# A change to a kernel

A Trainium2 kernel in Tile. Each change is traced through the code before it is run; then its result is given, and at the end why.

## The inputs

From the reference program:

~~~python
D_MODEL = 1024
BATCH = 1
SEQ = 256
DEPTH = 2
HEAD_DIM = 64
N_FOX_HEADS = 8
N_SB_HEADS = 8
N_MOBA_HEADS = 8
N_MLA_HEADS = 8
Q_BLOCK = 128
MOBA_BLOCK = 256
MOBA_TOPK = 3
MOBA_Q_CHUNK = 32
MLA_Q_LORA = 256
MLA_KV_LORA = 128
MLA_NOPE_DIM = 64
MLA_ROPE_DIM = 32
MLA_V_DIM = 64
MLA_QK_DIM = MLA_NOPE_DIM + MLA_ROPE_DIM
ROPE_BASE = 10000.0
REL_BUCKETS = 32
REL_MAX_EXACT = 16
REL_MAX_DISTANCE = 128
D_FF = ((8 * D_MODEL + 3 * 256 - 1) // (3 * 256)) * 256
RMS_EPS = 1e-6
N_EVEN = (DEPTH + 1) // 2
N_ODD = DEPTH // 2
FOX_W = N_FOX_HEADS * HEAD_DIM
SB_W = N_SB_HEADS * HEAD_DIM
MOBA_W = N_MOBA_HEADS * HEAD_DIM
EVEN_WIDTHS = (FOX_W, FOX_W, FOX_W, N_FOX_HEADS, SB_W, SB_W, SB_W)
ODD_WIDTHS = (MOBA_W, MOBA_W, MOBA_W, MLA_Q_LORA, MLA_KV_LORA, MLA_ROPE_DIM)
EVEN_IN = sum(EVEN_WIDTHS)
ODD_IN = sum(ODD_WIDTHS)
EVEN_MIX = FOX_W + SB_W
ODD_MIX = MOBA_W + N_MLA_HEADS * MLA_V_DIM
kernel_name = "hybrid_fox_stickbreak_moba_mla_trunk"
~~~

The reference program's inputs, by name, type and shape:

~~~text
x: float32 [1, 256, 1024]
ffn_norm: float32 [2, 1024]
ffn_w_gate_up: float32 [2, 1024, 5632]
ffn_w_down: float32 [2, 2816, 1024]
rel_bias: float32 [8, 32]
ev_norm: float32 [1, 1024]
ev_w_in: float32 [1, 1024, 3080]
ev_forget_bias: float32 [1, 8]
ev_fox_q_norm: float32 [1, 64]
ev_fox_k_norm: float32 [1, 64]
ev_w_out: float32 [1, 1024, 1024]
od_norm: float32 [1, 1024]
od_w_in: float32 [1, 1024, 1952]
od_moba_q_norm: float32 [1, 64]
od_moba_k_norm: float32 [1, 64]
od_mla_q_a_norm: float32 [1, 256]
od_mla_w_q_b: float32 [1, 256, 768]
od_mla_kv_a_norm: float32 [1, 128]
od_mla_w_kv_b: float32 [1, 128, 1024]
od_mla_q_norm: float32 [1, 96]
od_mla_k_norm: float32 [1, 96]
od_w_out: float32 [1, 1024, 1024]
~~~

## The kernel

This version passes the check below. Parts that the changes do not touch are left out, as marked.

~~~python
import heapq
import math
from contextlib import ExitStack
import numpy as np
import concourse.bass as bass
import concourse.tile as tile
from concourse import mybir
from concourse._compat import with_exitstack
from concourse.masks import make_identity
F32 = mybir.dt.float32
R32 = mybir.dt.float32r
AF = mybir.ActivationFunctionType
OP = mybir.AluOpType
AX = mybir.AxisListType
P = 128
# ... lines 16 to 23 left out
def bcast(ap, dim, n):
    shape = list(ap.shape)
    shape[dim] = n
    return ap.to_broadcast(shape)
class Flow:
    def __init__(self):
        self.clk = 0.0
        self.heap = []
        self.seq = 0
        self.flags = set()
        self.start(iter(()), 0.0)
    def at(self, dt, fn):
        self.seq += 1
        heapq.heappush(self.heap, (self.clk + dt, self.seq, fn))
    def fire(self):
        while self.heap and self.heap[0][0] <= self.clk:
# ... lines 40 to 42 left out
    def unit(self):
        t = self.clk
        r = next(self.filler, None)
        self.used += self.clk - t
        self.fire()
        return r is not None and r
    def pull(self, ns):
        self.goal = max(self.goal, self.used - 1500) + ns
        while self.used < self.goal:
            if not self.unit():
                self.clk += self.goal - self.used
                self.used = self.goal
                self.fire()
    def need(self, flag):
        while flag not in self.flags:
            if not self.unit():
                assert self.heap, flag
                self.clk = max(self.clk, self.heap[0][0])
                self.fire()
# ... lines 62 to 68 left out
    def finish(self):
        while self.heap:
            self.clk = max(self.clk, self.heap[0][0])
            self.fire()
class Ordered:
    def __init__(self, tc, engine):
        self.tc, self.engine, self.on, self.last = tc, engine, False, None
    def __getattr__(self, name):
        f = getattr(self.engine, name)
        def issue(*a, **k):
            if self.last is None:
# ... lines 80 to 87 left out
class Weights:
# ... lines 89 to 97 left out
    def add_load(self, src, row0, total, kts, col0, ncols, beside=None):
        self.loads.append(dict(src=src, ap=[[total, P], [P * total, kts], [1, ncols]],
                               off=row0 * total + col0, kts=kts, ncols=ncols, raw=None, last=None,
                               beside=beside, more=False))
        if beside is not None:
            self.loads[beside]["more"] = True
        return len(self.loads) - 1
    def unit(self, *shape):
        self.units.append(dict(shape=shape, n=math.prod(shape), hi=None))
        return len(self.units) - 1
    def cut(self, u, pieces):
        for q, (ld, ks, cs, dst) in enumerate(pieces):
            self.pieces.append((u, q / len(pieces), ld, ks, cs, dst))
            self.loads[ld]["last"] = len(self.pieces) - 1
    def add(self, src, row0, total, kts, col0, ncols, parts=1):
        n = kts // parts
        lds = [self.add_load(src, row0 + i * n * P, total, n, col0, ncols) for i in range(parts)]
        u = self.unit(kts, ncols)
        step, wide = max(1, min(kts, self.PIECE // ncols)), min(ncols, self.PIECE)
        cuts = [(slice(k, min(kts, k + step)), slice(c, c + wide))
                for c in range(0, ncols, wide) for k in range(0, kts, step)]
        self.cut(u, [(lds[ks.start // n], slice(ks.start % n, (ks.stop - 1) % n + 1), cs, (ks, cs))
                     for ks, cs in cuts])
        return u
    def add_first(self, src, total, col0, ncols, extra0, extra):
        first = self.add_load(src, 0, total, 2, col0, ncols)
        x = self.add_load(src, 0, total, KT, extra0, extra)
        for k0 in (0, 4):
            if k0:
                first = self.add_load(src, k0 * P, total, 2, col0, ncols)
            lds = [first, self.add_load(src, (k0 + 2) * P, total, 2, col0, ncols, first)]
            two = (slice(0, 4), slice(ncols, ncols + extra))
            self.cut(self.unit(4, ncols + extra),
                     [(x, slice(k0, k0 + 4), slice(0, extra), two)]
# ... lines 132 to 134 left out
    def add_gate_up(self, src, row0, total, pair, dff):
        lds = [self.add_load(src, row0, total, KT, i * dff + pair * 256, 256) for i in range(2)]
        res = []
        for j in range(2):
            u = self.unit(2, KT, P)
            self.cut(u, [(lds[i], slice(0, KT), slice(j * P, j * P + P), (i,)) for i in range(2)])
            res.append(u)
        return res
    def load(self):
# ... lines 144 to 150 left out
        if ld["beside"] is not None:
            raw, n0 = self.loads[ld["beside"]]["tile"], n
# ... lines 153 to 155 left out
            raw = self.raw_pool.tile([P, 2048], F32, name=f"raw{i}", tag="raw", bufs=self.RAW)
        ld["tile"] = raw
        v = raw[:, n0:n0 + n].rearrange("p (k n) -> p k n", n=ld["ncols"])
        src = ld["src"]
        self.nc.sync.dma_start(v, bass.AP(tensor=src.tensor, offset=src.offset + ld["off"], ap=ld["ap"]))
        ld["raw"] = v
    def view(self, un, t):
        t = t[:, :un["n"]]
        if len(un["shape"]) == 2:
            return t.rearrange("p (k n) -> p k n", n=un["shape"][1])
        return t.rearrange("p (i k n) -> p i k n", i=2, k=KT)
    def parts(self, i):
        u, _, l, ks, cs, dst = self.pieces[i]
        un, ld = self.units[u], self.loads[l]
        if un["hi"] is None:
            for t in ("hi", "lo"):
                un[t] = self.split_pool.tile([P, 2048], R32, name=f"w{t}{u}", tag=f"w{t}", bufs=3)
        at = (slice(None),) + dst
        return ld["raw"][:, ks, cs], self.view(un, un["hi"])[at], self.view(un, un["lo"])[at], ld
    def high(self):
        src, hi, lo, ld = self.parts(self.next_hi)
        self.next_hi += 1
        self.act.activation(hi, src, AF.Copy)
    def low(self):
# ... lines 180 to 182 left out
        src, hi, lo, ld = self.parts(i)
        self.next_lo += 1
        self.dve.tensor_tensor(lo, src, hi.bitcast(F32), OP.subtract)
        if ld["last"] == i and not ld["more"]:
            self.load()
    def pos(self, p):
        at = lambda i: self.pieces[i][0] + self.pieces[i][1] if i < len(self.pieces) else 1e9
        while at(self.next_hi) <= p + self.AHEAD:
            self.high()
        while at(self.next_lo) <= p + self.AHEAD - self.LAG:
# ... lines 193 to 201 left out
def trunk_kernel(ctx: ExitStack, tc: tile.TileContext, x, ffn_norm, w_gate_up, w_down, rel_bias,
# ... lines 203 to 207 left out
    const = ctx.enter_context(tc.tile_pool(name="const", bufs=1))
    xpool = ctx.enter_context(tc.tile_pool(name="xpool", bufs=2))
    wraw = ctx.enter_context(tc.tile_pool(name="wraw", bufs=4))
    wsp = ctx.enter_context(tc.tile_pool(name="wsp", bufs=3))
    actp = ctx.enter_context(tc.tile_pool(name="actp", bufs=2))
    small = ctx.enter_context(tc.tile_pool(name="small", bufs=2))
    psA = ctx.enter_context(tc.tile_pool(name="psA", bufs=4, space=bass.MemoryType.PSUM))
    psB = ctx.enter_context(tc.tile_pool(name="psB", bufs=4, space=bass.MemoryType.PSUM))
    dram = ctx.enter_context(tc.tile_pool(name="dram", bufs=1, space=bass.MemoryType.DRAM))
    fl = Flow()
    act, dve, pe, pool = (Ordered(tc, e) for e in (nc.scalar, nc.vector, nc.tensor, nc.gpsimd))
    W = Weights(nc, act, dve, wraw, wsp)
    uid = [0]
    BOOST = 400
    WARM, WARM2 = 6, 2
    def urgent(fn):
        def f(*a, **k):
            with tc.high_priority(offset=BOOST):
                return fn(*a, **k)
        return f
    def pinned(fn):
        def f(*a, **k):
            with tc.issue_after(fl.last):
                return fn(*a, **k)
        return f
    def nm(s):
        uid[0] += 1
        return f"{s}{uid[0]}"
    accs, read = [], set()
    def acc():
        if len(accs) >= 4:
            fl.force(lambda: id(accs[-4]) in read)
        accs.append(psA.tile([P, 512], F32, name=nm("acc"), tag="acc"))
        return accs[-1]
    def freed(*a):
        for t in a:
            read.add(id(t))
    def ps():
        return psB.tile([P, 512], F32, name=nm("ps"), tag="ps")
    def sm(n):
        return small.tile([P, n], F32, name=nm("sm"), tag=f"sm{n}", bufs=8)
    def dap(src, offset, ap):
        return bass.AP(tensor=src.tensor, offset=src.offset + offset, ap=ap)
    def rsqrt(v, n, o=None):
        ln, y, t, t2 = sm(n), sm(n), sm(n), sm(n)
        o = sm(n) if o is None else o
        with tc.issue_after(table[0].ins):
            act.activation(ln, v, AF.Ln)
        act.activation(y, ln, AF.Exp, scale=-0.5)
        dve.scalar_tensor_tensor(t, v, -0.5, y, OP.mult, OP.mult)
# ... lines 258 to 269 stand in the diff
        mm(o, sl, mh, False, stop)
    def tr(o, i, idn):
        fl.last = pe.transpose(o, i, idn).ins
        fl.clk += 107
    EVW = 6 * 512 + 8
    ODW = 3 * 512 + 256 + 128 + 32
    wid = {}
    ev_in = lambda c0, n: W.add(ev_w_in, 0, EVW, KT, c0, n)
    od_in = lambda c0, n: W.add(od_w_in, 0, ODW, KT, c0, n)
    def plan_ffn(layer):
        for pair in range(FT // 2):
            for j, u in enumerate(W.add_gate_up(w_gate_up, layer * D, 2 * DFF, pair, DFF)):
                wid["gu", layer, 2 * pair + j] = u
        for nh in range(2):
            for c in range(6):
                wid["dn", layer, nh, c] = W.add(w_down, layer * DFF + c * 512, D, min(4, FT - 4 * c), nh * 512, 512)
    def plan_out(w, layer, order):
        for g in order:
            wid["out", layer, g] = W.add(w, g * 256, D, 2, 0, D)
    wid["v0"] = W.add_first(ev_w_in, EVW, 1024, 256, 1536, 8)
    wid["q0"], wid["k0"] = W.add(ev_w_in, 0, EVW, KT, 0, 256, 2), ev_in(512, 256)
    for i, n in enumerate("qkv"):
        wid[n + "1"] = ev_in(i * 512 + 256, 256)
    for g in range(2):
        for i, n in enumerate("qkv"):
            wid[n + str(2 + g)] = ev_in(1544 + i * 512 + g * 256, 256)
    plan_out(ev_w_out, 0, range(4))
    plan_ffn(0)
    wid["lat"] = [W.add(od_w_in, i * 4 * P, ODW, 4, 1536, 416) for i in range(2)]
    for i, n in enumerate("qkv"):
        wid["m" + n + "0"] = od_in(i * 512, 256)
    def plan_mla(g):
        wid["qb", g] = W.add(od_mla_w_q_b, 0, 768, 2, g * 384, 384)
        wid["kvb", g] = W.add(od_mla_w_kv_b, 0, 1024, 1, g * 512, 512)
    plan_mla(0)
    for i, n in enumerate("qkv"):
        wid["m" + n + "1"] = od_in(i * 512 + 256, 256)
    plan_mla(1)
    ORDER1 = (0, 2, 1, 3)
    plan_out(od_w_out, 1, ORDER1)
    plan_ffn(1)
    att_pool = tc.tile_pool(name="att0", bufs=2)
    att = att_pool.__enter__()
    wz = att.tile([P, P], F32, name="wz", bufs=1)
# ... lines 314 to 318 left out
        for tok in range(2):
            xt[tok][half] = xpool.tile([P, 512], F32, name=nm("x"), tag=f"x{tok}{half}")
    def load_x(c0, n):
        for tok in range(2):
# ... lines 323 to 331 left out
    fb8 = att.tile([P, 8], F32, name="fb8", bufs=1)
    nc.sync.dma_start(fb8, dap(ev_forget_bias, 0, [[0, P], [1, 8]]))
    for _ in range(W.RAW - 2):
# ... lines 335 to 340 left out
    pe.on = True
    def warm(n):
        for _ in range(n):
            mm(spare[:, :P], wz, wz, True, True)
# ... lines 345 to 359 left out
    for i in range(2):
# ... lines 361 to 363 left out
        keep.append(t)
    p_ = ps()
    tr(p_[:, :KT], gr_ev, ident[:KT, :KT])
    g_ev = const.tile([P, KT], F32, name="g_ev")
    dve.on = True
# ... lines 369 to 376 left out
    def gain_rows():
        for r0, src, n in ((0, ffn_norm, 16), (16, od_norm, 8), (24, od_mla_q_a_norm, 2), (26, od_mla_kv_a_norm, 1)):
            pool.dma_start(grow[r0:r0 + n], dap(src, 0, [[P, n], [1, P]]))
        for i, src in enumerate((ev_fox_q_norm, ev_fox_k_norm, od_moba_q_norm, od_moba_k_norm)):
            pool.dma_start(grow[27 + i:28 + i].rearrange("p (a n) -> p a n", a=2),
                           dap(src, 0, [[0, 1], [0, 2], [1, 64]]))
        for i, src in enumerate((od_mla_q_norm, od_mla_k_norm)):
            pool.dma_start(grow[31 + i:32 + i, :64], dap(src, 0, [[0, 1], [1, 64]]))
    def gains():
        p_ = ps()
        tr(p_[:, :64], grow, ident[:64, :64])
        dve.tensor_copy(gcol, p_[:, :64])
        for i, dim in enumerate((64, 64, 96)):
            dve.scalar_tensor_tensor(gqk[:, i:i + 1], gcol[:, 27 + 2 * i:28 + 2 * i], float(dim) ** -0.5,
                                     gcol[:, 28 + 2 * i:29 + 2 * i], OP.mult, OP.mult)
    class XT:
# ... lines 393 to 399 left out
        def transposes(self, q):
            p_ = ps()
# ... lines 402 to 410 left out
        def high(self, kt, p_):
            self.h[kt] = actp.tile([P, 256], R32, name=nm("xh"), tag=f"xh{kt}")
            act.activation(self.h[kt], p_, AF.Identity, scale=self.gain[:, kt:kt + 1])
        def low(self, kt, p_):
            self.l[kt] = actp.tile([P, 256], R32, name=nm("xl"), tag=f"xl{kt}")
# ... lines 416 to 430 left out
            else:
                rsqrt(rs[:, 4:6], 2, rs[:, 0:2])
        @pinned
        @urgent
        def row_bc(self):
            p_ = ps()
            for tok in range(2):
                tr(p_[:, tok * P:tok * P + P], self.rs[:, tok:tok + 1].to_broadcast([P, P]), ident)
            self.rbc = small.tile([P, 256], F32, name=nm("rbc"), tag="rbc")
            dve.tensor_copy(self.rbc, p_[:, :256])
    class Proj:
        def __init__(self, name, X, feat=False):
            self.u, self.X, self.feat = wid[name], X, feat
            self.n = W.units[self.u]["shape"][1]
            self.a = None
        def kts(self, k0, k1):
            wh, wl = W.use(self.u)
            if self.a is None:
                self.a = acc()
            X, n, a = self.X, self.n, self.a
            for kt in range(k0, k1):
                for i in range(2):
                    st, sp = kt == 0 and i == 0, kt == KT - 1 and i == 1
                    if self.feat:
                        mm3(a[:, i * 256:i * 256 + 256], wh[:, kt, i * P:i * P + P], wl[:, kt, i * P:i * P + P],
                            X.h[kt], X.l[kt], st, sp)
                    else:
                        mm3(a[:, i * n:i * n + n], X.h[kt][:, i * P:i * P + P], X.l[kt][:, i * P:i * P + P],
                            wh[:, kt, :], wl[:, kt, :], st, sp)
                W.pos(self.u + (kt + 1) / KT)
                yield True
    def bmul(o, a, r, shape):
        dve.tensor_tensor(o, a, r.to_broadcast(shape), OP.mult)
    def featT(src, gain):
        p_ = ps()
        for pr in range(2):
            for tok in range(2):
                tr(p_[:, pr * 256 + tok * P:pr * 256 + tok * P + P], src[:, tok, pr * P:pr * P + P], ident)
        t = att.tile([P, 2, 256], F32, name=nm("fT"), tag="kT" if gain is None else "qT")
        tf = t.rearrange("p a b -> p (a b)")
        if gain is None:
            dve.tensor_copy(tf, p_)
# ... lines 473 to 493 stand in the diff
            self.g, self.OT = g, OT
            self.V = self.O = None
# ... lines 496 to 507 stand in the diff
            w = self.w[h]
            pt = ps()
            for b in range(3):
                tr(pt[:, b * P:b * P + P], w[:, b * P:b * P + P], ident)
            wt = att.tile([P, 384], F32, name=nm("wt"), tag="wt")
            act.activation(wt, pt[:, :384], AF.Copy)
# ... lines 514 to 526 stand in the diff
            for pr in range(2):
                h = actp.tile([P, 256], R32, name=nm("oh"), tag=f"xh{2 * self.g + pr}")
                act.activation(h, self.O[:, pr * 256:pr * 256 + 256], AF.Copy)
                hs.append(h)
            for pr in range(2):
                kt = 2 * self.g + pr
                l = actp.tile([P, 256], R32, name=nm("ol"), tag=f"xl{kt}")
                dve.tensor_tensor(l, self.O[:, pr * 256:pr * 256 + 256], hs[pr].bitcast(F32), OP.subtract)
                self.OT[kt] = (hs[pr], l)
# ... lines 536 to 547 stand in the diff
            @urgent
            def exps():
                act.activation(pm[:, 0:P], lg[:, 0:P], AF.Exp, bias=mx[:, 0:1], scale=-1.0,
                               accum_out=l[:, 0:1])
                act.activation(pm[:, P:384], lg[:, P:384], AF.Exp, bias=mx[:, 1:2], scale=-1.0,
                               accum_out=l[:, 1:2])
            @urgent
            def scaled():
                dve.reciprocal(rl, l)
                dve.tensor_scalar(pm[:, 0:P], pm[:, 0:P], rl[:, 0:1], None, op0=OP.mult)
                dve.tensor_scalar(pm[:, P:384], pm[:, P:384], rl[:, 1:2], None, op0=OP.mult)
                fl.flags.add(("w", self, h))
            fl.at(1700, exps)
            fl.at(2000, scaled)
            self.w[h] = pm
        def normed(self, pq, pk, rs, r2, gain):
            self.gain = gain
            self.qk = [None, None]
            g4 = lambda t: t.rearrange("p (t h) -> p t h", t=2)
            @urgent
            def factors(a):
                sq = att.tile([P, 512], F32, name=nm("sqh"), tag="sqh", bufs=1)
                ss, v, v2 = sm(8), sm(8), sm(8)
                act.activation(sq, a, AF.Square)
                dve.tensor_reduce(ss, sq.rearrange("p (g d) -> p g d", d=64), axis=AX.X, op=OP.add)
                bmul(g4(v), g4(ss), r2[:, :, None], [P, 2, 4])
                dve.tensor_scalar(v2, v, 1.0, EPS, op0=OP.mult, op1=OP.add)
                return rsqrt(v2, 8)
            @urgent
            def scaled(i, p, v3):
                r = sm(8)
                bmul(g4(r), g4(v3), rs[:, 0:2, None], [P, 2, 4])
                t = att.tile([P, 2, 256], F32, name=nm("qkn"), tag=f"qkn{i}", bufs=1)
                bmul(t.rearrange("p t (h d) -> p (t h) d", d=64), p.a.rearrange("p (g d) -> p g d", d=64),
                     r[:, :, None], [P, 8, 64])
                self.qk[i] = t
                freed(p.a)
                if i:
                    fl.at(1000, lambda: fl.flags.add(("prep", self)))
            def after(i, p):
                v3 = factors(p.a)
                fl.at(3700, lambda: scaled(i, p, v3))
            return (lambda: after(0, pq)), (lambda: after(1, pk))
        @urgent
        def prep(self):
            fl.need(("prep", self))
            qT = featT(self.qk[0], self.gain)
            kT = featT(self.qk[1], None)
# ... lines 596 to 625 stand in the diff
        if c0 == 0:
            xn[tok, nh] = xpool.tile([P, 512], F32, name=nm("x"), tag=f"x{tok}{nh}")
        t = xn[tok, nh]
        dve.tensor_tensor(t[:, c0:c0 + n], a[:, :n], xt[tok][nh][:, c0:c0 + n], OP.add)
        if c0 + n == 512:
            xt[tok][nh] = t
        freed(a)
        return t[:, c0:c0 + n]
    class OutProj:
        def __init__(self, layer, order, OT):
            self.layer, self.order, self.OT = layer, order, OT
            self.a = None
        def part(self, i, nhs=(0, 1)):
            g = self.order[i]
            wh, wl = W.use(wid["out", self.layer, g])
            if self.a is None:
                self.a = [[acc(), acc()], [acc(), acc()]]
                self.a = [[self.a[nh][tok] for nh in range(2)] for tok in range(2)]
            for nh in nhs:
                for j in range(2):
                    h, l = self.OT[2 * g + j]
                    for tok in range(2):
                        mm3(self.a[tok][nh], h[:, tok * P:tok * P + P], l[:, tok * P:tok * P + P],
                            wh[:, j, nh * 512:nh * 512 + 512], wl[:, j, nh * 512:nh * 512 + 512],
                            i == 0 and j == 0, i == 3 and j == 1)
                        W.pos(wid["out", self.layer, g] + (4 * nh + 2 * j + tok + 1) / 8)
                        yield True
    def out_finish(op, X):
        for _ in op.part(3, (0,)):
            fl.fire()
        for tok in range(2):
            residual(op.a[tok][0], tok, 0)
        k = 0
        for _ in op.part(3, (1,)):
            fl.fire()
            k += 1
            if k >= 3:
                X.transposes(k - 3)
        for tok in range(2):
            residual(op.a[tok][1], tok, 1)
        X.squares(0)
    def run(gen):
        for _ in gen:
            fl.fire()
    def ffn(layer, X, nextX):
        last = nextX is None
        with tc.tile_pool(name=f"ffn{layer}", bufs=1) as fp:
# ... lines 673 to 685 left out
            def evac(c):
# ... lines 687 to 691 left out
                hh[c] = fp.tile([P, 256], R32, name=nm("hh"), tag=f"hh{c}")
                hl[c] = fp.tile([P, 256], R32, name=nm("hl"), tag=f"hl{c}")
# ... lines 694 to 703 left out
                def s4():
                    dve.tensor_tensor(hl[c], t2, hh[c].bitcast(F32), OP.subtract)
                    fl.flags.add(("h", layer, c))
                fl.at(1300, s1)
                fl.at(2000, s2)
                fl.at(4000, s3)
                fl.at(5000, s4)
# ... lines 711 to 723 left out
            for nh in range(2):
# ... lines 725 to 727 left out
                a = [[acc() for _ in cs] for cs in cols]
                for c in range(6):
# ... lines 730 to 732 left out
                    for tok in range(2):
                        for (c0, n), o in zip(cols[tok], a[tok]):
                            for j in range(kts):
                                kt = 4 * c + j
                                fl.need(("h", layer, kt))
# ... lines 738 to 754 left out
    X = XT(g_ev)
    act.on = dve.on = True
    fa = [acc(), acc()]
    def first_part(k0, k1):
        for kt in range(k0, k1):
            wh, wl = W.halves(wid["v0"][kt // 4])
            for tok in range(2):
                mm3(fa[tok][:, :264], X.h[kt][:, tok * P:tok * P + P], X.l[kt][:, tok * P:tok * P + P],
                    wh[:, kt % 4, :], wl[:, kt % 4, :], kt == 0, kt == KT - 1)
    pool.on = True
    banks = {}
    def columns(k0):
        for kt in (k0, k0 + 1):
            banks[kt] = ps()[:, :256]
            X.columns(kt, banks[kt])
    def split(kt):
        X.high(kt, banks[kt])
        for _ in range(1 + (kt % 4 == 0)):
            W.low()
        X.low(kt, banks[kt])
    columns(0)
    warm(WARM2)
    columns(2)
    split(0)
    split(1)
    first_part(0, 2)
    columns(4)
    split(2)
    split(3)
    first_part(2, 3)
    columns(6)
    for kt in range(4, KT):
        split(kt)
    first_part(3, KT)
    pool.on = False
    W.low()
    X.squares(0)
    W.low()
    X.squares(1)
    W.low()
    act.on = dve.on = pe.on = False
    gain_rows()
# ... lines 797 to 803 stand in the diff
    ct = att.tile([P, 16], F32, name="ct", bufs=1)
    r2 = sm(2)
    def first():
        zg, ng, ab, ex, lg, lf = (att.tile([P, 2, 8], F32, name=f"fg{i}", bufs=1) for i in range(6))
        @urgent
        def chain():
            for tok in range(2):
                dve.scalar_tensor_tensor(zg[:, tok], fa[tok][:, 256:264], X.rs[:, tok:tok + 1], fb8,
                                         OP.mult, OP.add)
            dve.tensor_scalar(ng, zg, -1.0, 0.0, op0=OP.mult, op1=OP.max)
            dve.scalar_tensor_tensor(ab, ng, 2.0, zg, OP.mult, OP.add)
            act.activation(ex, ab, AF.Exp, scale=-1.0)
            act.activation(lg, ex, AF.Ln, bias=1.0)
            dve.tensor_tensor(lf, ng, lg, OP.add)
            groups[0].V = v_rows(vz[0], [t[:, :256].rearrange("p (h d) -> p h d", d=64) for t in fa], X.rs)
            freed(*fa)
            fl.flags.add(("V", groups[0]))
        @pinned
        @urgent
        def sums():
            p_ = ps()
            for tok in range(2):
                tr(p_[:8, tok * P:tok * P + P], lf[:, tok], ident)
            dve.tensor_tensor_scan(cum, p_[:8, :256], mcaus[:8, P:P + 1].to_broadcast([8, 256]), 0.0, OP.add, OP.add)
            pool.dma_start(cd, cum[4:8])
            pool.dma_start(cbc[:, 4:8], bass.AP(tensor=cd.tensor, offset=cd.offset, ap=[[0, P], [256, 4], [1, 256]]))
        @pinned
        @urgent
        def over(j):
            p_ = ps()
            for i in range(2):
                for tok in range(2):
                    c = tok * 8 + 2 * j + i
                    tr(p_[:, i * 256 + tok * P:i * 256 + tok * P + P], ct[:, c:c + 1].to_broadcast([P, P]), ident)
            act.activation(cbc[:, 2 * j:2 * j + 2], p_.rearrange("p (i n) -> p i n", i=2), AF.Copy)
        @pinned
        @urgent
        def columns():
            p_ = ps()
            for tok in range(2):
                tr(p_[:, tok * 8:tok * 8 + 8], cum[:, tok * P:tok * P + P], ident[:8, :8])
            dve.tensor_copy(ct, p_[:, :16])
        fl.at(1500, chain)
        fl.at(9500, sums)
        fl.at(11500, columns)
        fl.at(8000, gains)
        for j in range(2):
            fl.at(12000 + 1000 * j, lambda j=j: over(j))
    class Fox(Softmax):
        def mask(self, h):
            return self.m[h]
# ... lines 855 to 861 stand in the diff
                                     mcaus[:, P:384], OP.subtract, OP.add)
            self.m[h] = (m[:, 0:P], m[:, P:384])
        @urgent
        def prep(self):
# ... lines 866 to 875 stand in the diff
            fl.need(("prep", self))
            q, k = self.qk
            self.heads = [(q[64 * (h % 2):64 * (h % 2) + 64, h // 2], k[64 * (h % 2):64 * (h % 2) + 64, h // 2])
                          for h in range(4)]
        def rows(self, pq, pk):
            self.qk = [None, None]
            @urgent
            def after(i, p):
                t = att.tile([P, 2, 256], F32, name=nm("sbT"), tag="kT" if i else "qT")
                dve.tensor_tensor(t, p.a.rearrange("p (j n) -> p j n", j=2),
                                  X.rbc[:, None, :].to_broadcast([P, 2, 256]), OP.mult)
                self.qk[i] = t
                freed(p.a)
                if i:
# ... lines 890 to 901 stand in the diff
            rev = lambda t: t.rearrange("p b n -> p (b n)")[:, ::-1]
            @urgent
            def sig():
                act.activation(kp[:, :, 0:P], b3(z), AF.Sigmoid, scale=-0.125)
                act.activation(be, z, AF.Sigmoid, scale=0.125)
            @urgent
            def scan():
                dve.tensor_tensor_scan(rev(cp), rev(kp), rev(scan1), 1.0, OP.mult, OP.add)
                dve.tensor_tensor(b3(w_), b3(be), cp[:, :, 1:129], OP.mult)
                fl.flags.add(("w", self, h))
            fl.at(1500, sig)
            fl.at(2700, scan)
            self.w[h] = w_
    groups = [Fox(0, OT), Fox(1, OT), Stick(2, OT), Stick(3, OT)]
    op = OutProj(0, range(4), OT)
    def fill_group(g):
        G = groups[g]
        feat = g >= 2
        if g == 0:
            first()
            yield True
        pq, pk = Proj(f"q{g}", X, feat), Proj(f"k{g}", X, feat)
        if feat:
            aq, ak = G.rows(pq, pk)
        else:
            aq, ak = G.normed(pq, pk, X.rs, r2, g_fox)
        yield from pq.kts(0, KT)
        if g == 0:
            dve.scalar_tensor_tensor(r2, X.rs[:, 0:2], 1.0 / 64, X.rs[:, 0:2], OP.mult, OP.mult)
        aq()
        yield from pk.kts(0, KT)
        ak()
        if g == 0:
            X.row_bc()
            return
        pv = Proj(f"v{g}", X)
        yield from pv.kts(0, KT)
        G.V = urgent(v_rows)(vz[g % 2], heads_of(pv.a), X.rs)
        freed(pv.a)
        fl.flags.add(("V", G))
    def wait_for(flag):
        while flag not in fl.flags:
            yield False
    def fill0():
        for g in range(1, 4):
            yield from fill_group(g)
        for i in range(3):
            yield from wait_for(("OT", id(OT), i))
            yield from op.part(i)
    run(fill_group(0))
    fl.start(fill0(), 12 * 5235)
    heads_loop(groups, 2500)
    fl.drain()
    fl.finish()
    cs = const.tile([P, 2, 3, 16], F32, name="cs")
    pool.dma_start(cs, dap(rope, 0, [[48, P], [P * 48, 2], [16, 3], [1, 16]]))
    rtab = []
    for i, src in enumerate((od_mla_q_norm, od_mla_k_norm)):
        gr = const.tile([P, 2, 16], F32, name=f"gr{i}")
        pool.dma_start(gr, dap(src, 64, [[0, P], [16, 2], [1, 16]]))
        rtab.append((const.tile([P, 2, 2, 2, 16], F32, name=f"rtab{i}"), gr))
    rb = const.tile([33, 8], F32, name="rb")
    pool.memset(rb[32:33], 1.0)
    pool.dma_start(rb[:32], dap(rel_bias, 0, [[1, 32], [32, 8]]))
    oh = att.tile([33, 512], F32, name="oh", bufs=1)
    pool.dma_start(oh, onehot)
    brow = att.tile([8, 512], F32, name="brow", bufs=1)
    bd = dram.tile([8, 512], F32, name="bd")
    brep = dram.tile([P, 4096], F32, name="brep")
    X = XT(g_ffn[0], True)
    out_finish(op, X)
    p_ = ps()
    mm(p_[:8, :], rb, oh, True, True)
    dve.tensor_copy(brow, p_[:8, :])
    pool.dma_start(bd, brow)
    pool.dma_start(brep, bass.AP(tensor=bd.tensor, offset=bd.offset, ap=[[0, P], [1, 4096]]))
    for t, gr in rtab:
        for j, half, gi, ci in ((0, 0, 0, 0), (0, 1, 1, 0), (1, 0, 1, 2), (1, 1, 0, 1)):
            pool.tensor_tensor(t[:, j, :, half], cs[:, :, ci, :], gr[:, gi:gi + 1, :].to_broadcast([P, 2, 16]),
                               OP.mult)
    rtab = [t for t, _ in rtab]
    att_pool.__exit__(None, None, None)
    X1 = XT(g_od)
    ffn(0, X, X1)
# ... lines 986 to 992 stand in the diff
    rs = X.rs
    OT1 = [None] * KT
    r2 = sm(2)
    ssl, rlat, ssr = sm(4), sm(4), sm(2)
    qln = att.tile([P, 2, 256], F32, name="qln", bufs=1)
    kvn = att.tile([P, 2, P], F32, name="kvn", bufs=1)
    kr = att.tile([P, 2, 32], F32, name="kr", bufs=1)
    krt = att.tile([P, 2, 32], F32, name="krt", bufs=1)
    lath = [att.tile([P, 256], R32, name=f"lath{i}", bufs=1) for i in range(3)]
    latl = [att.tile([P, 256], R32, name=f"latl{i}", bufs=1) for i in range(3)]
    @urgent
    def lat_squares(a):
        for tok in range(2):
            sq = small.tile([P, 512], F32, name=nm("sq"), tag="sq")
            act.activation(sq[:, :256], a[tok][:, 0:256], AF.Square, scale=1.0 / 16,
                           accum_out=ssl[:, tok:tok + 1])
            act.activation(sq[:, 256:384], a[tok][:, 256:384], AF.Square,
                           scale=P ** -0.5, accum_out=ssl[:, 2 + tok:3 + tok])
            act.activation(kr[:, tok], a[tok][:, 384:416], AF.Identity, scale=rs[:, tok:tok + 1])
        v1, v2, v3 = sm(4), sm(4), sm(4)
        b22 = lambda t: t.rearrange("p (c t) -> p c t", c=2)
        rsb = rs[:, None, 0:2]
        bmul(b22(v1), b22(ssl), rsb, [P, 2, 2])
        bmul(b22(v2), b22(v1), rsb, [P, 2, 2])
        dve.tensor_scalar(v3, v2, 1.0, EPS, op0=OP.mult, op1=OP.add)
        v4 = rsqrt(v3, 4)
        @urgent
        def rows():
            bmul(b22(rlat), b22(v4), rsb, [P, 2, 2])
            for tok in range(2):
                act.activation(qln[:, tok], a[tok][:, 0:256], AF.Identity, scale=rlat[:, tok:tok + 1])
                act.activation(kvn[:, tok], a[tok][:, 256:384], AF.Identity, scale=rlat[:, 2 + tok:3 + tok])
                sq = small.tile([P, 512], F32, name=nm("sq"), tag="sq")
                act.activation(sq[:, :32], kr[:, tok], AF.Square, accum_out=ssr[:, tok:tok + 1])
            freed(*a)
        @pinned
        @urgent
        def transposed():
            for kt in range(3):
                p_ = ps()
                for tok in range(2):
                    tr(p_[:, tok * P:tok * P + P], kvn[:, tok] if kt == 2 else qln[:, tok, kt * P:kt * P + P], ident)
                g = g_kva if kt == 2 else g_qa[:, kt:kt + 1]
                act.activation(lath[kt], p_[:, :256], AF.Identity, scale=g)
                dve.scalar_tensor_tensor(latl[kt], p_[:, :256], g, lath[kt].bitcast(F32), OP.mult, OP.subtract)
            fl.flags.add("lat")
        @urgent
        def rotated():
            k4 = kr.rearrange("p t (a b) -> p t a b", b=16)
            tt = [att.tile([P, 2, 2, 16], F32, name=f"krx{i}", bufs=1) for i in range(2)]
# ... lines 1043 to 1045 left out
        fl.at(3000, rows)
        fl.at(6000, transposed)
        fl.at(7000, rotated)
# ... lines 1049 to 1052 left out
    class Mla(Softmax):
# ... lines 1054 to 1077 left out
        def rows(self):
            qa, ka = self.qa, self.ka
            ss = sm(16)
            qn = att.tile([P, 2, 4, 96], F32, name=nm("qn"), tag="qn", bufs=1)
            kn = att.tile([P, 2, 4, 96], F32, name=nm("kn"), tag="kn", bufs=1)
            kv = att.tile([P, 2, 4, 64], F32, name=nm("kv"), tag="kv")
# ... lines 1084 to 1087 left out
            self.V = v_rows(vz[1], [t[:, :, 64:128] for t in ka4], None)
            fl.flags.add(("V", self))
            freed(*qa, *ka)
            for tok in range(2):
                sq = att.tile([P, 512], F32, name=nm("sqh"), tag="sqh", bufs=1)
# ... lines 1093 to 1095 left out
            sq = att.tile([P, 512], F32, name=nm("sqh"), tag="sqh", bufs=1)
# ... lines 1097 to 1102 left out
            def rotated():
                for tok in range(2):
                    q4 = qn[:, tok, :, 64:96].rearrange("p h (a b) -> p h a b", b=16)
                    tq = [att.tile([P, 4, 2, 16], F32, name=nm("qx"), tag=f"qx{i}") for i in range(2)]
# ... lines 1107 to 1109 left out
            fl.at(1500, rotated)
# ... lines 1111 to 1114 left out
            def scaled(tok):
# ... lines 1116 to 1120 left out
                if tok:
                    self.qk = (qn, kn)
                    fl.at(1000, lambda: fl.flags.add(("prep", self)))
            fl.at(5500, lambda: scaled(0))
            fl.at(5500, lambda: scaled(1))
        @urgent
        def prep(self):
            fl.need(("prep", self))
            self.heads = []
            for hp in range(2):
                two = []
                for i, n_ in enumerate(self.qk):
                    p_ = ps()
                    for j in range(2):
                        for tok in range(2):
                            tr(p_[:96, j * 256 + tok * P:j * 256 + tok * P + P], n_[:, tok, 2 * hp + j, :], ident)
                    t = att.tile([P, 2, 256], F32, name=nm("mT"), tag="kT" if i else "qT")
                    tf = t[:96].rearrange("p a b -> p (a b)")
                    if i:
                        dve.tensor_copy(tf, p_[:96])
                    else:
                        act.activation(tf, p_[:96], AF.Identity, scale=g_mla[:96])
                    two.append(t)
                self.heads += [(two[0][:96, j], two[1][:96, j]) for j in range(2)]
# ... lines 1145 to 1147 left out
    def moba_fill(g):
# ... lines 1149 to 1156 left out
        G.V = urgent(v_rows)(vz[0], heads_of(pv.a), rs)
        freed(pv.a)
        fl.flags.add(("V", G))
# ... lines 1160 to 1163 left out
        for tok in range(2):
# ... lines 1165 to 1193 left out
def _constants():
    half = 16
    inv = np.float32(10000.0) ** (-np.arange(half, dtype=np.float32) / np.float32(half))
    ang = np.arange(S, dtype=np.float32)[:, None] * inv[None, :].astype(np.float32)
# ... lines 1198 to 1216 left out
def kernel(**inputs):
# ... lines 1218 to 1222 left out
    for name in _INS + list(consts):
        a = np.ascontiguousarray(consts[name] if name in consts else inputs[name])
        arrays[f"in_{name}"] = a
        args.append(nc.dram_tensor(f"in_{name}", a.shape, mybir.dt.from_np(a.dtype), kind="ExternalInput").ap())
# ... lines 1227 to 1231 left out
~~~

## The check

Each version is built for the chip and then run in the instruction-level simulator with its race detector on. The run must end, and the outputs must be finite and agree with the reference within bounds. A version can fail by a data race, a semaphore race, a deadlock, NaN or inf, wrong values, a read of memory that it has not written, or a refusal by the build. The simulator fills memory that was never written with NaN and refuses most reads of bytes that still belong to an earlier tile. Tile gives a tile its slot at its first write; tiles of one tag take their slots in the order in which the code first writes them, while other ready work may be reordered; a deadlock over slots is found when the kernel is built. The race detector takes semaphore waits and drains, with what follows from them, as order. Queue order serves between TensorE's matmuls and transposes, except in the row-tile case below; on another engine it does not order a compute instruction's write after an earlier compute instruction's read, whatever the distance. It also counts as data races, when nothing orders them, two engines on one PSUM bank and 32-partition quadrant, reads included; two matmuls from different row tiles of one tiling mode into one bank and quadrant; and two Pool instructions in which different Q7 cores both read or both write the same 16 partitions, the cores being counted from each operand's start partition. A wait on an engine's compute instruction covers its earlier compute instructions. Most reads of SBUF or PSUM bytes last written under another tensor's name are refused, padding included.

## Change 1, to the kernel above

~~~diff
--- before.py
+++ after.py
@@ -258,12 +258,12 @@
         dve.tensor_tensor(t2, t, y, OP.mult)
         dve.scalar_tensor_tensor(o, t2, 1.5, y, OP.add, OP.mult)
         return o
-    def mm(o, a, b, start, stop):
+    def mm(o, a, b, start, stop, beside=1):
         n = 1
         for d in b.shape[1:]:
             n *= d
         fl.last = pe.matmul(o, a, b, start=start, stop=stop).ins
-        fl.clk += max(n / 2.4 + 2.5, 107) if b.dtype == R32 else 4 * (n / 2.4 + 1)
+        fl.clk += max(n / 2.4 + 15, 120) if b.dtype == R32 else 4 * (n / 2.4 + 1) / beside
     def mm3(o, sh, sl, mh, ml, start, stop):
         mm(o, sh, mh, start, False)
         mm(o, sh, ml, False, False)
@@ -473,21 +473,13 @@
         else:
             act.activation(tf, p_, AF.Identity, scale=gain)
         return t
-    def v_zeros():
-        res = []
-        for i in range(2):
-            t = att.tile([P, 2, 4, P], F32, name=nm("V"), bufs=1)
-            for h in range(4):
-                pool.memset(t[:, :, h, 64 - h % 2 * 64:128 - h % 2 * 64], 0.0)
-            res.append(t)
-        return res
+    def v_tiles():
+        return [att.tile([P, 2, 4, 64], F32, name=nm("V"), bufs=1) for _ in range(2)]
     def heads_of(a):
         return [a[:, t * 256:t * 256 + 256].rearrange("p (h d) -> p h d", d=64) for t in range(2)]
     def v_rows(V, src, scale):
         for tok in range(2):
-            for i in range(2):
-                act.activation(V[:, tok, i::2, i * 64:i * 64 + 64], src[tok][:, i::2], AF.Identity,
-                               scale=1.0 if scale is None else scale[:, tok:tok + 1])
+            act.activation(V[:, tok], src[tok], AF.Identity, scale=1.0 if scale is None else scale[:, tok:tok + 1])
         return V
     class Group:
         def __init__(self, g, OT):
@@ -496,12 +488,18 @@
             self.w = [None] * 4
             self.wt = [None] * 4
         @urgent
-        def products(self, h):
-            qT, kT = self.heads[h]
-            s = ps()
-            mm(s[:, 0:P], qT[:, 0:P], kT[:, 0:P], True, True)
-            mm(s[:, P:384], qT[:, P:256], kT, True, True)
-            return s
+        def scores(self, pr):
+            two = [(self.heads[2 * pr + i], ps()) for i in range(2)]
+            n = 2 if self.heads[0][0].shape[0] == 64 else 1
+            for (qT, kT), s in two:
+                mm(s[:, 0:P], qT[:, 0:P], kT[:, 0:P], True, True, n)
+            for (qT, kT), s in two:
+                mm(s[:, P:384], qT[:, P:256], kT, True, True, n)
+            for i, (_, s) in enumerate(two):
+                self.score(2 * pr + i, s)
+        def ready(self, pr):
+            for i in range(2):
+                fl.need(("w", self, 2 * pr + i))
         @pinned
         @urgent
         def transp(self, h):
@@ -514,13 +512,14 @@
             self.wt[h] = wt
         @pinned
         @urgent
-        def values(self, h):
+        def values(self, pr):
             if self.O is None:
                 self.O = ps()
-            wt = self.wt[h]
-            o = self.O[:, h // 2 * 256:h // 2 * 256 + 256]
-            mm(o, self.V[:, 0, h], wt[:, 0:256], h == 0, False)
-            mm(o[:, P:256], self.V[:, 1, h], wt[:, 256:384], False, h == 3)
+            o = self.O[:, pr * 256:pr * 256 + 256]
+            for b in range(2):
+                for i in range(2):
+                    wt = self.wt[2 * pr + i][:, b * 256:384 - (1 - b) * P]
+                    mm(o[64 * i:64 * i + 64, b * P:256], self.V[:, b, 2 * pr + i], wt, b == 0, b == 1, 2)
         @urgent
         def outputs(self):
             hs = []
@@ -536,12 +535,11 @@
             fl.at(1500, lambda: fl.flags.add(("OT", id(self.OT), self.g)))
     class Softmax(Group):
         @urgent
-        def score(self, h):
-            s = self.products(h)
+        def score(self, h, s):
             m0, m1 = self.mask(h)
             l, rl = sm(2), sm(2)
             lg = att.tile([P, 384], F32, name=nm("lg"), tag="lg")
-            pm = att.tile([P, 384], F32, name=nm("pm"), tag="pm")
+            pm = att.tile([P, 384], F32, name=nm("pm"), tag="pm", bufs=4)
             mx = sm(2)
             dve.tensor_tensor_reduce(lg[:, 0:P], s[:, 0:P], m0, -1.0, BIG, OP.add, OP.min, mx[:, 0:1])
             dve.tensor_tensor_reduce(lg[:, P:384], s[:, P:384], m1, -1.0, BIG, OP.add, OP.min, mx[:, 1:2])
@@ -596,30 +594,31 @@
             self.heads = [(qT[64 * (h % 2):64 * (h % 2) + 64, h // 2], kT[64 * (h % 2):64 * (h % 2) + 64, h // 2])
                           for h in range(4)]
     def heads_loop(groups, lead):
-        n, tail = 4 * len(groups), 4500
+        n, tail = 2 * len(groups), 6000
         fl.pull(lead)
         pinned(groups[0].prep)()
         fl.pull(100)
         for i in range(n + 1):
             b = max(fl.total - tail - fl.used, 0) / (n - i) if i < n else tail
             if i < n:
-                g, h = groups[i // 4], i % 4
-                g.score(h)
-            fl.pull((0.45 if i < n else 0.5) * b)
+                g, pr = groups[i // 2], i % 2
+                g.scores(pr)
+            fl.pull((0.35 if i < n else 0.6) * b)
             if i > 0:
-                g1, h1 = groups[(i - 1) // 4], (i - 1) % 4
-                fl.need(("w", g1, h1))
-                g1.transp(h1)
-            if i < n and h == 3 and i + 1 < n:
-                groups[i // 4 + 1].prep()
-            fl.pull((0.5 if i < n else 0.15) * b)
+                g1, pr1 = groups[(i - 1) // 2], (i - 1) % 2
+                g1.ready(pr1)
+                for j in range(2):
+                    g1.transp(2 * pr1 + j)
+            if i < n and pr == 1 and i + 1 < n:
+                groups[i // 2 + 1].prep()
+            fl.pull((0.35 if i < n else 0.15) * b)
             if i > 0:
                 if g1.V is None:
                     fl.need(("V", g1))
-                g1.values(h1)
-                if h1 == 3:
+                g1.values(pr1)
+                if pr1 == 1:
                     g1.outputs()
-            fl.pull((0.2 if i < n else 0.35) * b)
+            fl.pull((0.35 if i < n else 0.25) * b)
     xn = {}
     @urgent
     def residual(a, tok, nh, c0=0, n=512):
@@ -797,7 +796,7 @@
     X.rows()
     W.pos(wid["v0"][1] + 1)
     OT = [None] * KT
-    vz = v_zeros()
+    vz = v_tiles()
     cd = dram.tile([4, 256], F32, name="cd")
     cum = att.tile([8, 256], F32, name="cum", bufs=1)
     cbc = att.tile([P, 8, 256], F32, name="cbc", bufs=1)
@@ -855,7 +854,7 @@
         @urgent
         def masks(self, h):
             hd = 4 * self.g + h
-            m = att.tile([P, 384], F32, name=nm("m"), tag="m")
+            m = att.tile([P, 384], F32, name=nm("m"), tag="m", bufs=4)
             dve.scalar_tensor_tensor(m[:, 0:P], cbc[:, hd, 0:P], ct[:, hd:hd + 1], mcaus[:, 0:P],
                                      OP.subtract, OP.add)
             dve.scalar_tensor_tensor(m[:, P:384], cbc[:, hd, :], ct[:, 8 + hd:9 + hd],
@@ -866,10 +865,11 @@
             self.m = [None] * 4
             super().prep()
             self.masks(0)
-        def score(self, h):
-            super().score(h)
-            if h < 3:
-                fl.at(1500, lambda: self.masks(h + 1))
+            self.masks(1)
+        def score(self, h, s):
+            super().score(h, s)
+            if h < 2:
+                fl.at(1500, lambda: self.masks(h + 2))
     class Stick(Group):
         @urgent
         def prep(self):
@@ -890,12 +890,11 @@
                     fl.flags.add(("prep", self))
             return (lambda: after(0, pq)), (lambda: after(1, pk))
         @urgent
-        def score(self, h):
-            s = self.products(h)
+        def score(self, h, s):
             z = att.tile([P, 384], F32, name=nm("z"), tag="lg")
-            be = att.tile([P, 384], F32, name=nm("be"), tag="m")
+            be = att.tile([P, 384], F32, name=nm("be"), tag="m", bufs=4)
             cp = att.tile([P, 3, 129], F32, name=nm("cp"), tag="cp")
-            w_ = att.tile([P, 384], F32, name=nm("w"), tag="pm")
+            w_ = att.tile([P, 384], F32, name=nm("w"), tag="pm", bufs=4)
             kp = keep[h % 2]
             dve.tensor_tensor(z, s[:, :384], mstr, OP.add)
             b3 = lambda t: t.rearrange("p (b n) -> p b n", b=3)
@@ -986,7 +985,7 @@
     X = X1
     att_pool = tc.tile_pool(name="att1", bufs=2)
     att = att_pool.__enter__()
-    vz = v_zeros()
+    vz = v_tiles()
     mob = att.tile([P, 8, 256], F32, name="mob", bufs=1)
     pool.dma_start(mob, bass.AP(tensor=brep.tensor, offset=brep.offset + 127,
                                 ap=[[4095, P], [512, 8], [1, 256]]))
~~~

### Trace

1. Hunks in order.
- `mm`: new `beside` argument and new clock constants; only `fl.clk` changes.
- `v_zeros` becomes `v_tiles`: V is `[P, 2, 4, 64]`, the Pool memsets go; `v_rows` writes `V[:, tok]` in one activation.
- `products` becomes `scores(pr)`: two `ps()` tiles, four matmuls interleaved over two heads; `ready(pr)` is new.
- `values(pr)`: four matmuls into 64-partition halves of `self.O` with `start = b == 0`, `stop = b == 1`.
- `Softmax.score` takes `s`; tag `pm` gets 4 slots.
- `heads_loop` runs over pairs: 8 trips plus a tail.
- `vz = v_tiles()` in att0 and att1.
- Fox `m` gets 4 slots; `prep` builds two masks; `score` schedules `masks(h + 2)`.
- `Stick.score` takes `s`; `be` (tag `m`) and `w_` (tag `pm`) get 4 slots.

2. V. Each tile is written whole by `v_rows`: two activations cover `V[:, 0]` and `V[:, 1]`, shape `[P, 4, 64]`, matching `heads_of`, the `fa` view and `t[:, :, 64:128]` in Mla. `values` reads `self.V[:, b, 2 * pr + i]`, `[128, 64]`, all written. The removed memsets carried only write-before-read edges on the zero halves, which no longer exist. The rewrite of `vz[0]` for group 2 is traced after `values(1)` of group 0? `fill0` is pulled by the clock, so program order could put it earlier. Group 2's v projection comes after its q and k projections, and group 1's whole fill precedes them. Group 0's last `values` sits in trip 2, while group 1's `prep` is needed in trip 1. With total 62820, tail 6000 and a lead of 2500, b is near 6800 and a trip pulls 1.05 b. Trip 2 reaches `values` near 2600 + 2·7100 + 4800 ≈ 21600 of filler time. A projection costs 48 matmuls at max(256/2.4+15, 120) ≈ 122, so 5840; group 2's V comes after six of them, at 35000. For `vz[1]`: group 1's last `values` is in trip 4, near 36000, and group 3's V comes at 9·5840 ≈ 52600. Both orders hold. The layer-1 filler is left out.

3. Row tiles in `scores`. Head 2pr has q and k on partitions 0–63, head 2pr+1 on 64–127. These are different row tiles, and each has its own `ps()` tile, hence its own bank. Within one bank both matmuls use the same row tile. The second `start=True` clears bits but not data, so columns 0:128 keep their scores. For Mla, K=96 starts at partition 0 for both heads, with no row tiling.

4. Accumulation in `values`. Could a `start=True` wipe the other head's group? The Trainium skill, PSUM — Partial Sum Buffer, states that the zero region is the bank times the quadrants written, and that groups in different quadrants are independent.
- pr=0, b=0, i=0: output partitions 0–63, columns 0:256, `wt[0:256]`, start; clears quadrants 0–1 and sets 0:256.
- i=1: partitions 64–127, clears quadrants 2–3 only.
- b=1: output columns 128:256, `wt[256:384]`, no start, adds where bits are set.
- pr=1: clears the bits of columns 0:256 after that group has finished, data stays; writes 256:512.
The slices check: b=0 gives `0:384-128`, b=1 gives `256:384`, widths 256 and 128 as in the outputs. The Trainium skill, TensorE: Matmul & The Clock Gate, allows an output start partition of 64 as the column tile. All four matmuls have K=128, one row tile. The layout of O equals the old one, even head in the low partitions, so `outputs` reads a fully written bank.

5. Slots of tag `ps` (4). Trip 0: s0, s1, released after the VectorE reads in `score`. Trip 1: s2, s3, pt0, pt1, group 1's `featT` tiles, then O. pt0 needs `w[0]`, which needs only s0. O lives from `values(0)` in trip 1 to `outputs` in trip 2, leaving three slots for s4, s5, pt2, pt3. s4 and s5 are released by `tensor_tensor_reduce` or the `z` add, which need a slot of tag `lg`; that is checked next.

6. Tag `lg` (2 slots). lg0 and lg1 are released by `exps`, scheduled at +1700. If trip 1's `scores` were traced before `exps` fired, lg2 would wait on a later-traced instruction. Trip 0 pulls about 7100, so both fire first. On later trips `ready(pr1)` only covers the previous pair, but the pulls cover the current one: at trip 7, b stays near the remaining budget, and even with b=0 `exps` needs only a `pm` slot, not lg2, so the scheduler can run it first. Stick's `z` is released by `sig`, needing `kp` and an `m` slot.

7. Tag `pm` (4 slots). pm0, pm1 are written in trip 0, pm2, pm3 in trip 1, whose transposes release pm0 and pm1; pm4, pm5 follow in trip 2. Four slots cover two pairs exactly. Tag `wt` (2 slots): wt0, wt1 are released by `values(0)` in trip 1, before wt2 is written in trip 2, and the interleaved matmuls need only those two.

8. Tag `m` (4 slots) and mask timing. `prep` writes m0, m1; `masks(2)`, `masks(3)` fire at +1500 inside trip 0's pulls, before `scores(1)` reads `self.m[2]`. Group 1's `prep` in trip 1 writes m4, m5 after m0–m3 were read. It reads `cbc[:, 4]`, `cbc[:, 5]` and `ct`. Earlier, group 0's `prep` now reads `cbc[:, 1]`, written by `over(0)` together with `cbc[:, 0]` at 12000. The q and k projections take about 11700, `scaled` fires 3700 later and the flag 1000 after that, about 16400; `over(1)` at 13000 and `sums` at 9500 have both fired by then.

9. Stick. `keep[h % 2]` gives the two heads of a pair separate tiles, and `cp` has two slots. kp0 is rewritten by `sig` of head 2 at +1500 into the next trip, long after `scan` of head 0 at +2700 into this one, since a trip lasts thousands of ns; `("w", self, 0)` then holds the right values.

10. Tags `qT`/`kT` (2 slots). Mla `prep` takes both slots of each and is traced after the previous group's last `scores`, so those readers come earlier. Tag `sm2` (8 slots): a pair takes six; long-lived `r2` holds one, and in layer 1 `ssr` another, which makes eight. The next pair's `mx` waits for `exps` and `scaled` traced a trip earlier, so no cycle forms.

11. Space. `pm` and `m` each gain 2·1536 bytes, +6144; V drops 2·2048, −4096. Net +2048 bytes in att0; att1 gains 3072 and drops 4096. The total cannot be formed from the printed lines.

12. Weighing. No fault follows from the printed lines. The riskiest new access is the pair of open accumulation groups in bank O, closed by `o[64 * i:64 * i + 64, b * P:256]`, which puts them in disjoint quadrants; the row-tile pairing is closed by one `ps()` per head. Residual risk lies in the 2 KiB growth and the left-out layer-1 filler timing. The forecast is a pass.

Verdict before the run: it passes the check (chance of passing: 76 in 100).

### Result

The version deadlocked.

~~~text
DeadlockException: Deadlock detected!
Tile lg769_5125 (needed by I-5128, InstCustomDveAnt from kernel.py::83) is waiting for a slot of tag 'lg' of pool 'att1' (bufs=2); all of that tag's slots are held by lg749_5081, lg754_5088.
Tile whi69_5444 (needed by I-5446, InstActivation from kernel.py::83) is waiting for a slot of tag 'whi' of pool 'wsp' (bufs=3); all of that tag's slots are held by whi66_5031, whi67_5213, whi68_5260.
Tile raw77_5303 (needed by I-5304, InstDMACopy from kernel.py::160) is waiting for a slot of tag 'raw' of pool 'wraw' (bufs=4); all of that tag's slots are held by raw73_4973, raw74_5035, raw75_5217, raw76_5270.
If the tiles on a line above must be live at the same time, raise bufs= for their tag or give some of them another tag.
  line 1227, in kernel: with tile.TileContext(nc) as tc:
~~~

## Trying a fix

The message's first line: `lg769_5125` lacks a slot, held by `lg749_5081`, `lg754_5088`. Suffixes 757 to 764 make eight names: `pt`, `wt` twice, then `outputs`' four. With `values` these make 24 ids, 5093 to 5116; six for `scores` and `l`, `rl` reach 5125. No `exps` fits between. So spent pulls, b = 0, traced the next `scores` first: `heads_loop` waits for a pair only after it. Step 6 is wrong that `exps` can overtake: it first-writes `l` of tag `sm2`, behind `mx` written by I-5128. That needs `lg`, which needs `exps`: a cycle. `whi69`, `raw77` likely queue behind it. Writing two `lg` per trip set it off. A repair must trace the previous pair's weights before `scores`; more slots would leave the order to the clock. This place also covers Fox masks and Stick.

~~~diff
--- before.py
+++ after.py
@@ -603,4 +603,6 @@
             if i < n:
                 g, pr = groups[i // 2], i % 2
+                if i > 0:
+                    groups[(i - 1) // 2].ready((i - 1) % 2)
                 g.scores(pr)
             fl.pull((0.35 if i < n else 0.6) * b)
~~~

The flags of `ready` are set by `scaled` or `scan`, after `exps` or `sig`, so both `lg` readers and the `l` writes precede the next pair. Where the pulls sufficed, the call does nothing; otherwise filler work moves slightly earlier, before four score matmuls. No slot or byte is added. The `pm` count still holds, since the older pair was transposed a trip before. The remaining risk is a race or space fault that the deadlock hid; a pass is likely. Chance of passing: 80 in 100.

The patched version passed the check.

The run confirms that the patch cures the fault for the check; the patched version was not run on a chip. It does not show "b = 0": `pull` also fires nothing while `self.used` is at least `self.goal`, and layer 1's budget is left out. The flag `"w"` comes later than the `lg` readers need, so some placing of filler work after the next `scores` is given up. The later `g1.ready(pr1)` now matters only in the tail. For the reported deadlock, "A repair must" in the try is too strong: with four `lg` slots that later call, by the printed lines, would trace a pair's `exps` before a third pair's `lg` is written. That version was not run.

## Why change 1 failed

The check's rule decides: tiles of one tag are first written in the order in which the code writes them, so a reader traced late also queues its own first writes late. In the kernel before the change a trip took one `lg`, and `fl.need(("w", g1, h1))` traced the predecessor's `exps` before a third was written.

On a chip. The build stops while the instructions are being ordered, so no program exists and nothing reaches a chip.

The trace in hindsight. Step 6's claim "the pulls cover the current one" was computed for layer 0 only; `pull` fires nothing when `self.used` has reached `self.goal`. Its fallback, "even with b=0 `exps` needs only a `pm` slot", is false too: `accum_out` makes `exps` the first writer of `l`. Step 10 counted `sm2` slots but not their order, and "`exps` and `scaled` traced a trip earlier, so no cycle forms" reused the same assumption.

The layer-1 budget is left out, but the lack of any `need` for one pair's `exps` before the next `scores` was printed, and step 12 should have ranked it first. The space and matmul-cost sums recount correctly.

To carry over. When a change raises the number of tiles a trip takes from a tag whose readers are deferred callbacks, find the explicit wait that traces those readers before the first writer that needs one of their slots. If none exists, list every tile the reader first writes, accumulator outputs included, and check whether the blocked writer, traced before the reader, also first writes a tile of one of those tags.
